# Second-pair mixer phase (`mixers2`): recurrence chains cut into per-step pieces, with the Scalar and Vector engines put under the manual schedule

A Trainium2 kernel in Tile, reviewed for correctness before it was run.

## The reference

~~~python
import math
import jax, jax.numpy as jnp
from jax import lax
import numpy as np
D_MODEL = 1024
BATCH = 1
SEQ = 2048
DEPTH = 1
HEAD_DIM = 64
CONV_WIDTH = D_MODEL // 2
CONV_GROUPS = CONV_WIDTH // HEAD_DIM
CONV_K = 3
LRU_WIDTH = D_MODEL
LRU_HEADS = LRU_WIDTH // HEAD_DIM
LRU_CONV_K = 4
LRU_C = 8.0
MIX_WIDTH = CONV_WIDTH + LRU_WIDTH
IN_COLS = 3 * CONV_WIDTH + 2 * LRU_WIDTH
D_FF = 4 * D_MODEL
EPS = 1e-6
kernel_name = "hymba_style_shortconv_rglru_block"
def rmsnorm(x, g):
    xf = x.astype(jnp.float32)
    y = xf * lax.rsqrt(jnp.mean(xf * xf, axis=-1, keepdims=True) + EPS)
    return (y * g.astype(jnp.float32)).astype(x.dtype)
def causal_dwconv(x, w):
    k_len = w.shape[0]
    s = x.shape[1]
    xp = jnp.pad(x, ((0, 0), (k_len - 1, 0), (0, 0)))
    y = w[0] * xp[:, 0:s]
    for k in range(1, k_len):
        y = y + w[k] * xp[:, k:k + s]
    return y
def block_diag_linear(x, w, b):
    bt, s, _ = x.shape
    xh = x.reshape(bt, s, LRU_HEADS, HEAD_DIM)
    y = jnp.einsum('bshi,hij->bshj', xh, w).reshape(bt, s, LRU_WIDTH)
    return y + b
def rg_lru(x, w_a, b_a, w_x, b_x, lam):
    r = jax.nn.sigmoid(block_diag_linear(x, w_a, b_a).astype(jnp.float32))
    i = jax.nn.sigmoid(block_diag_linear(x, w_x, b_x).astype(jnp.float32))
    log_a = -LRU_C * r * jax.nn.softplus(-lam.astype(jnp.float32))
    a = jnp.exp(log_a)
    mult = jnp.sqrt(-jnp.expm1(2.0 * log_a))
    bx = mult * (i * x.astype(jnp.float32))
    def combine(lhs, rhs):
        a1, b1 = lhs
        a2, b2 = rhs
        return a1 * a2, a2 * b1 + b2
    _, h = lax.associative_scan(combine, (a, bx), axis=1)
    return h.astype(x.dtype)
def setup_inputs(seed: int = 0) -> dict:
    key = jax.random.key(seed)
    ks = jax.random.split(key, 20)
    L = DEPTH
    nrm = jax.random.normal
    x = nrm(ks[0], (BATCH, SEQ, D_MODEL), jnp.float32)
    norm_mix_g = 1.0 + 0.02 * nrm(ks[1], (L, D_MODEL), jnp.float32)
    w_in = nrm(ks[2], (L, D_MODEL, IN_COLS), jnp.float32) * D_MODEL ** -0.5
    conv_w = nrm(ks[3], (L, CONV_K, CONV_WIDTH), jnp.float32) * CONV_K ** -0.5
    rnn_conv_w = nrm(ks[4], (L, LRU_CONV_K, LRU_WIDTH), jnp.float32) * LRU_CONV_K ** -0.5
    rnn_conv_b = 0.01 * nrm(ks[5], (L, LRU_WIDTH), jnp.float32)
    w_a = nrm(ks[6], (L, LRU_HEADS, HEAD_DIM, HEAD_DIM), jnp.float32) * HEAD_DIM ** -0.5
    b_a = 0.01 * nrm(ks[7], (L, LRU_WIDTH), jnp.float32)
    w_x = nrm(ks[8], (L, LRU_HEADS, HEAD_DIM, HEAD_DIM), jnp.float32) * HEAD_DIM ** -0.5
    b_x = 0.01 * nrm(ks[9], (L, LRU_WIDTH), jnp.float32)
    a_c = jax.random.uniform(ks[10], (L, LRU_WIDTH), jnp.float32, 0.9, 0.999)
    s = a_c ** (1.0 / LRU_C)
    lru_lambda = jnp.log(s) - jnp.log1p(-s)
    g_norm_conv = 1.0 + 0.02 * nrm(ks[11], (L, CONV_WIDTH), jnp.float32)
    g_norm_rnn = 1.0 + 0.02 * nrm(ks[12], (L, LRU_WIDTH), jnp.float32)
    w_out = nrm(ks[13], (L, MIX_WIDTH, D_MODEL), jnp.float32) * MIX_WIDTH ** -0.5
    norm_mlp_g = 1.0 + 0.02 * nrm(ks[14], (L, D_MODEL), jnp.float32)
    w_mlp_in = nrm(ks[15], (L, D_MODEL, D_FF), jnp.float32) * D_MODEL ** -0.5
    w_mlp_out = nrm(ks[16], (L, D_FF, D_MODEL), jnp.float32) * D_FF ** -0.5
    final_norm_g = 1.0 + 0.02 * nrm(ks[17], (D_MODEL,), jnp.float32)
    return {"x": x, "norm_mix_g": norm_mix_g, "w_in": w_in, "conv_w": conv_w,
            "rnn_conv_w": rnn_conv_w, "rnn_conv_b": rnn_conv_b,
            "w_a": w_a, "b_a": b_a, "w_x": w_x, "b_x": b_x,
            "lru_lambda": lru_lambda, "g_norm_conv": g_norm_conv,
            "g_norm_rnn": g_norm_rnn, "w_out": w_out, "norm_mlp_g": norm_mlp_g,
            "w_mlp_in": w_mlp_in, "w_mlp_out": w_mlp_out,
            "final_norm_g": final_norm_g}
def reference(x, norm_mix_g, w_in, conv_w, rnn_conv_w, rnn_conv_b, w_a, b_a,
              w_x, b_x, lru_lambda, g_norm_conv, g_norm_rnn, w_out,
              norm_mlp_g, w_mlp_in, w_mlp_out, final_norm_g):
    split_pts = [CONV_WIDTH, 2 * CONV_WIDTH, 3 * CONV_WIDTH,
                 3 * CONV_WIDTH + LRU_WIDTH]
    for l in range(DEPTH):
        h = rmsnorm(x, norm_mix_g[l])
        u = jnp.einsum('bsd,dc->bsc', h, w_in[l])
        gate_b, gate_c, v, x_r, g = jnp.split(u, split_pts, axis=-1)
        y_conv = gate_b * causal_dwconv(gate_c * v, conv_w[l])
        xr = causal_dwconv(x_r, rnn_conv_w[l]) + rnn_conv_b[l]
        y_rnn = rg_lru(xr, w_a[l], b_a[l], w_x[l], b_x[l], lru_lambda[l])
        y_rnn = y_rnn * jax.nn.gelu(g)
        y = jnp.concatenate([rmsnorm(y_conv, g_norm_conv[l]),
                             rmsnorm(y_rnn, g_norm_rnn[l])], axis=-1)
        x = x + jnp.einsum('bsc,cd->bsd', y, w_out[l])
        h = rmsnorm(x, norm_mlp_g[l])
        z = jnp.square(jax.nn.relu(jnp.einsum('bsd,df->bsf', h, w_mlp_in[l])))
        x = x + jnp.einsum('bsf,fd->bsd', z, w_mlp_out[l])
    return rmsnorm(x, final_norm_g)
_drawn_inputs = setup_inputs
def setup_inputs(seed=0):
    import zlib
    import numpy as np
    out = dict(_drawn_inputs(seed))
    spreads = {}
    factors = {'b_a': 28.086,
     'b_x': 21.869,
     'g_norm_conv': 82.129,
     'g_norm_rnn': 62.939,
     'norm_mlp_g': 13.776,
     'final_norm_g': 23.358}
    for name, (base, spread) in spreads.items():
        noise = np.random.default_rng([zlib.crc32(name.encode()), seed]).standard_normal(out[name].shape)
        drawn = base * np.exp(spread * noise) if base else spread * noise
        out[name] = __import__('jax').numpy.asarray(drawn.astype(out[name].dtype))
    for name, factor in factors.items():
        out[name] = (out[name] * factor).astype(out[name].dtype)
    return out
~~~

## The kernel before

This version passed the check below.

Parts that the change does not touch are left out, as marked.

~~~python
from contextlib import ExitStack
import concourse.bass as bass
import concourse.tile as tile
from concourse import mybir
from concourse._compat import with_exitstack
from concourse.masks import make_identity
F32 = mybir.dt.float32
F32R = mybir.dt.float32r
AF = mybir.ActivationFunctionType
ALU = mybir.AluOpType
MUL, ADD, SUB, MAX = ALU.mult, ALU.add, ALU.subtract, ALU.max
P = 128
SEQ = 2048
D = 1024
KD = D // P
TB = 512
NB = SEQ // TB
NT = TB // P
NLRU = 8
NCONV = 4
COL_B, COL_C, COL_V, COL_X, COL_G = 0, 512, 1024, 1536, 2560
DFF = 4096
NS = DFF // 512
EPS = 1e-6
TSLOTS = 27
WSLOTS = 15
WARM = 6
AHEAD = 2
OUT_AHEAD = 2
# ... lines 30 to 32 left out
IN_AHEAD = 3
SOONER = 200
PERIOD = 4
BG_FROM = 14
BG_UNITS = 24
BG_STEPS = 2
ORDER = (1, 2, 6, 5, 7, 3, 4)
def KEEP(u, n):
    return 3 <= u < n + 3
ROWS = [
# ... lines 43 to 68 left out
):
    nc = tc.nc
    V = nc.vector
# ... lines 72 to 77 left out
    cp = ctx.enter_context(tc.tile_pool(name="cp", bufs=1))
    hp = ctx.enter_context(tc.tile_pool(name="hp", bufs=2))
    tp = ctx.enter_context(tc.tile_pool(name="tp", bufs=TSLOTS))
    wp = ctx.enter_context(tc.tile_pool(name="wp", bufs=WSLOTS))
    xp = ctx.enter_context(tc.tile_pool(name="xp", bufs=3))
    sp = ctx.enter_context(tc.tile_pool(name="sp", bufs=4))
    dp = ctx.enter_context(
        tc.tile_pool(name="dp", bufs=2, space=bass.MemoryType.DRAM)
    )
    psp = ctx.enter_context(
        tc.tile_pool(name="psp", bufs=4, space=bass.MemoryType.PSUM)
    )
    elsewhere = set()
    def temp(name, shape=(P, 2, TB), dt=F32):
        if name in elsewhere:
            return wp.tile(list(shape), dt, tag="w", name=name)
        return tp.tile(list(shape), dt, tag="t", name=name)
    def wtile(name, shape, dt=F32):
        return wp.tile(list(shape), dt, tag="w", name=name)
    def psum(name, shape=(P, 2, TB)):
        return psp.tile(list(shape), F32, tag="ps", name=name)
    def wide(name, extra):
        return xp.tile([P, 2, TB + extra], F32, tag="x", name=name)
    def small(name):
        return sp.tile([P, NT], F32, tag=name, name=name)
# ... lines 103 to 114 left out
    PAIRED = 2
    UNITS = ("x0", "g0", "x1", "c0", "g1", "x2", "v0", "g2", "x3", "b0", "g3", "c1", "v1", "b1")
    COLS = dict(x=COL_X, g=COL_G, c=COL_C, v=COL_V, b=COL_B)
# ... lines 118 to 126 left out
    NU = len(UNITS) + 6
    cache = {}
    def put_by(u, tiles):
        cache[units[u][0]] = []
        for part in tiles:
            row = []
            for t in part:
                d = dp.tile(list(t.shape), F32, name="d_w")
# ... lines 135 to 140 left out
    def load_tiles(srcs, shape, name, new):
# ... lines 142 to 146 left out
        return tiles
    def split_into(hi, lo, src, lo_engine=None):
        nc.scalar.copy(hi, src)
        return (lo_engine or V).tensor_tensor(lo, src, hi.bitcast(F32), SUB).ins
# ... lines 151 to 179 left out
    def take(nm, ahead=AHEAD, lo_engine=None):
# ... lines 181 to 191 left out
        return splits.pop(u)
    def passes(s, m):
        return [(s[0], m[0]), (s[0], m[1]), (s[1], m[0])]
    def mm_cols(ps, w, h, j, lo=0, hi=TB, ks=range(KD)):
        for k in ks:
            pl = passes(w, h)
# ... lines 198 to 206 left out
    def col_unit(nm, h, ahead=AHEAD):
# ... lines 208 to 217 left out
        return ps
    def mm_rows(ps, y, w, j, t, first, final):
        pl = passes(y, w)
        for i, (ys, ws) in enumerate(pl):
# ... lines 222 to 229 left out
    ident = cp.tile([P, P], F32, name="ident")
# ... lines 231 to 233 left out
    ones_r = cp.tile([P, P], F32R, name="ones_r")
# ... lines 235 to 260 left out
    def x_half(b, t, dh):
        return xt[b, t // 2, dh][:, t % 2, :]
    def gain(src):
        g = temp("gain", (P, D))
        nc.sync.dma_start(g, src[None, :].broadcast_to([P, D]))
# ... lines 266 to 277 left out
    def keep_gates():
        for t in gates[:2]:
            d = dp.tile([P, NLRU, P], F32, name="d_gate")
# ... lines 281 to 292 left out
    prm = cp.tile([P, nrows], F32, name="prm")
# ... lines 294 to 309 left out
    warm = cp.tile([P, 1], F32, name="warm")
# ... lines 311 to 332 left out
    HALF = [slice(0, 512), slice(512, D)]
    def norm_tile(b, t, g):
# ... lines 335 to 345 left out
        return xs, root
    def squares(b, ts):
        s2 = [small("s2_%d" % i)[:, : len(ts)] for i in range(2)]
        for i in range(2):
# ... lines 350 to 379 left out
    def new_h():
        return (
            hp.tile([P, KD, TB], F32R, tag="h", name="h_hi"),
            hp.tile([P, KD, TB], F32R, tag="h", name="h_lo"),
        )
    def to_h(xs, h, t, parts=1):
        ps = psum("tps", (P, KD, P))
        for k in range(KD):
# ... lines 388 to 465 left out
    split_unit(3)
    def par(nm, i):
        return prm[:, off[nm] + i : off[nm] + i + 1]
    lam = prm[:, off["lru_lambda"] : off["lru_lambda"] + 8]
    L8 = [P, NLRU]
    sp4 = cp.tile(L8, F32, name="sp4")
    sp8 = cp.tile(L8, F32, name="sp8")
    l_neg = cp.tile(L8, F32, name="l_neg")
    l_u = cp.tile(L8, F32, name="l_u")
    def softplus_begin():
        l_abs = cp.tile(L8, F32, name="l_abs")
# ... lines 477 to 479 left out
    def softplus_end():
        l_d, l_w, l_w2, l_s = (cp.tile(L8, F32, name="l_" + n) for n in ("d", "w", "w2", "s"))
# ... lines 482 to 494 left out
    halo = cp.tile([P, NLRU, 3], F32, name="halo")
    haloc = cp.tile([P, NCONV, 2], F32, name="haloc")
    state = cp.tile([P, NLRU, 1], F32, name="state")
    nc.gpsimd.memset(halo, 0.0)
    nc.gpsimd.memset(haloc, 0.0)
    nc.gpsimd.memset(state, 0.0)
    def split_y(y, nm, c0):
        hi = temp("y_hi", dt=F32R)
        lo = temp("y_lo", dt=F32R)
# ... lines 504 to 509 left out
        return (hi, lo)
    def add_sq(acc, y, q):
        made_at["sq"] = nc.scalar.activation(q, y, AF.Square).ins
        if acc is None:
            return q
        V.tensor_add(acc, acc, q)
        return acc
    def fold(acc):
        V.tensor_add(acc[:, 0, :], acc[:, 0, :], acc[:, 1, :])
    def stats(acc, n, nm, ps=None):
        if ps is None:
            ps = psum("sps", (P, NT))
# ... lines 522 to 534 left out
    def lru_take(pr, psx, row=None):
# ... lines 536 to 543 left out
        return xr_in
    def lru_conv(pr, xr_in):
        c0 = 2 * pr
        xr = temp("xr")
# ... lines 548 to 566 left out
        return xr
    def lru_split(xr):
        xr_hl = (temp("xr_hi", dt=F32R), temp("xr_lo", dt=F32R))
        made_at["xr_lo"] = split_into(*xr_hl, xr)
        return xr_hl
    def lru_gelu(pr, h, row=None):
# ... lines 573 to 579 left out
        return s
    def lru_gates(pr, xr, xr_hl, gs):
        c0 = 2 * pr
        r = temp("r")
# ... lines 584 to 609 left out
        return r, gi, v, gs
    def lru_scan(pr, st, acc):
        c0 = 2 * pr
        r, gi, v, s = st
# ... lines 614 to 624 left out
        return (v, acc) if s is None else lru_out(v, s, acc)
    def lru_out(v, s, acc):
        V.tensor_mul(s, v, s)
        return s, add_sq(acc, s, v)
    def conv_c(pr, h, row2=None):
# ... lines 630 to 635 left out
        return gc
    def conv_v(pr, h, gc, row=None):
        c0 = 2 * pr
        psv = col_unit("v%d" % pr, h)
# ... lines 640 to 646 left out
        return u, cv[:, :, 0:TB]
    def conv_taps(c0, cv):
        u = temp("u")
        for j in range(2):
# ... lines 651 to 661 left out
        return u
    def conv_b(pr, h, acc, uq):
        u, q = uq
        psb = col_unit("b%d" % pr, h)
        V.tensor_mul(u, psb, u)
        return u, add_sq(acc, u, q)
    def spill(nm, t):
        d = dp.tile(list(t.shape), F32, name="d_" + nm)
        made_at["sp"] = nc.sync.dma_start(d, t).ins
        return d
    def refill(nm, d):
        t = temp(nm, tuple(d.shape))
        made_at["sp"] = nc.sync.dma_start(t, d).ins
        return t
    def split_new(src, new, nm, lo_engine=None):
        shape = list(src.shape)
        hi = new(nm + "_hi", shape, F32R)
# ... lines 679 to 681 left out
    class Up:
        def __init__(self, s, by_act=False):
            self.s = s
            self.by_act = by_act
# ... lines 686 to 714 left out
        def multiply(self, i, H):
# ... lines 716 to 729 left out
            for j in range(2):
                for k in range(4):
                    for n, (ws, hs) in enumerate(pl):
# ... lines 733 to 739 left out
                        )
        def drain(self, i, Z):
            def snap(ps):
                t = temp("snap")
                nc.scalar.copy(t, ps)
                return t
            def square(t):
                if self.s < 3 or self.by_act:
                    nc.scalar.activation(t, t, AF.Relu)
# ... lines 749 to 787 left out
    class Down:
        def __init__(self, s):
            self.s = s
            self.ready = {}
# ... lines 792 to 845 left out
        def multiply_last(self, after):
# ... lines 847 to 850 left out
            for t in (0, 2, 1, 3):
# ... lines 852 to 862 left out
                after(t, self.x[t // 2][:, t % 2, :])
        def drain(self, i, b):
            def add(b, dh, ps):
                for th in range(2):
                    V.tensor_add(xt[b, th, dh], ps[th], xt[b, th, dh])
# ... lines 868 to 881 left out
    class Finish:
        def __init__(self, b, dh):
            self.b, self.dh = b, dh
            self.ss = [small("fs_%d" % i) for i in range(2)]
            self.rs = small("fs_r")
        def square(self, t, dh, junk):
            nc.scalar.activation(
                junk, x_half(self.b, t, dh), AF.Square, accum_out=self.ss[dh][:, t : t + 1]
            )
        def first(self):
            self.g = gain(final_norm_g)
            self.junk = temp("sq")
# ... lines 894 to 897 left out
            V.tensor_scalar(self.ss[self.dh], self.ss[self.dh], 1.0 / D, EPS, MUL, ADD)
        def add(self, t, ps):
            dh = 1 - self.dh
            if ps is not None:
# ... lines 902 to 926 left out
        def rows(self, t0, n):
            dh = 1 - self.dh
            for t in range(t0, t0 + n):
# ... lines 930 to 936 left out
                nc.sync.dma_start(outf[r0 : r0 + P, HALF[dh]], xv)
        def tiles(self, other):
            held = []
            def end(t):
# ... lines 941 to 954 left out
    bcs = [cp.tile([P, TB], F32, name="bcs%d" % i) for i in range(2)]
    factors = {}
    nxt = {}
    def next_part(b, n, ps=None):
# ... lines 959 to 961 left out
        if n < 4:
# ... lines 963 to 971 left out
            for k in range(2):
                c = 2 * th + k
                nc.scalar.activation(
                    r[:, k], r[:, k], AF.Square, accum_out=nxt["s2"][dh][:, c : c + 1]
                )
        elif n == 4:
            nxt["rs"] = norm_rows(nxt["s2"], NT)
        elif n == 6:
            nxt["diag"] = diagonal(nxt["rs"], NT)
        elif n == 8:
            nc.scalar.copy(bcs[b == NB - 1], spread(nxt["diag"], NT, ps))
    def next_scale(b, q):
        scale_rows(xtt[b, q], 2 * q, bcs[b == NB - 1], 2)
    def next_h():
        nxt["h"] = new_h()
    def next_split(b, q, lo_engine=None):
        ks = slice(2 * q, 2 * q + 2)
        split_into(nxt["h"][0][:, ks], nxt["h"][1][:, ks], xtt[b, q], lo_engine)
    def mixers(b, h, early=None):
        def part(n):
            next_part(b + 1, n)
            if b + 1 == PAIRED:
                next_part(b + 2, n)
        accA = accB = None
        ysB, ysA = [None] * 4, [None] * 2
        row = row2 = None
        if b == 0:
            row, row2 = (row0[:, j : j + 1, :].broadcast_to([P, 2, TB]) for j in range(2))
        xr = lru_conv(0, lru_take(0, col_unit("x0", h), row))
        if early:
            early()
        xs = lru_split(xr)
        if b == 0:
            with tc.issue_after(made_at["xr_lo"]):
                split_gates(gate_raw)
                softplus_begin()
                softplus_end()
        gs = lru_gelu(0, h, row)
        x_in = lru_take(1, col_unit("x1", h), row)
        gc = conv_c(0, h, row2)
        part(0)
        part(1)
        st = lru_gates(0, xr, xs, gs)
        xr = lru_conv(1, x_in)
        ysB[0], accB = lru_scan(0, st, accB)
        xs = lru_split(xr)
        gs = lru_gelu(1, h, row)
        x_in = lru_take(2, col_unit("x2", h), row)
        part(2)
        part(3)
        u = conv_v(0, h, gc, row)
        st = lru_gates(1, xr, xs, gs)
        xr = lru_conv(2, x_in)
        ysB[1], accB = lru_scan(1, st, accB)
        xs = lru_split(xr)
        gs = lru_gelu(2, h, row)
        x_in = lru_take(3, col_unit("x3", h), row)
        part(4)
        ysA[0], accA = conv_b(0, h, accA, u)
        st = lru_gates(2, xr, xs, gs)
        xr = lru_conv(3, x_in)
        ysB[2], accB = lru_scan(2, st, accB)
        xs = lru_split(xr)
        gs = lru_gelu(3, h, row)
        gc = conv_c(1, h, row2)
        st = lru_gates(3, xr, xs, gs)
        ysB[3], accB = lru_scan(3, st, accB)
        fold(accB)
        part(6)
        load_x(b)
        yB = split_y(ysB[0], "g_norm_rnn", 0)
        u = conv_v(1, h, gc, row)
        y1 = split_y(ysB[1], "g_norm_rnn", 2)
        ysA[1], accA = conv_b(1, h, accA, u)
        return ysA, [yB, y1] + ysB[2:], accA, accB
    def conv_stats(acc):
        fold(acc)
        return stats(acc, 512, "A")
    HALVES = {
        "x0": ("x0", "x1"), "x1": ("x2", "x3"), "g0": ("g0", "g1"), "g1": ("g2", "g3"),
        "c": ("c0", "c1"), "v": ("v0", "v1"), "b": ("b0", "b1"),
    }
    PORDER = ("x0", "g0", "x1", "g1", "c", "v", "b")
    sums_of = {}
    in_mlp = []
    def prepare_sums():
        tt = V.tensor_tensor
        W = [P, 4, 256]
        def load(nm, f, k):
            t = xp.tile(W, F32, tag="x", name="w_in") if in_mlp else temp("w_in", W)
            unit = HALVES[nm][f]
            nc.sync.dma_start(t, src_col(w_in, COLS[unit[0]] + 256 * int(unit[1]))[0][k])
            return t
        def split(src):
            hi = temp("sum_hi", W, F32R)
            split_into(hi, src.bitcast(F32R), src)
            return hi
        def put(nm, i, hi, src):
            row = []
            for t in (hi.bitcast(F32), src):
                d = dp.tile(W, F32, name="d_sum")
                nc.sync.dma_start(d, t)
                row.append(d)
            sums_of[nm, i] = row
        for nm in PORDER:
            a11, a21 = load(nm, 0, 0), load(nm, 1, 0)
            yield
            a22 = load(nm, 1, 1)
            yield
            s3 = temp("s3", W)
            tt(s3, a11, a21, SUB)
            tt(a21, a21, a22, ADD)
            yield
            tt(a11, a21, a11, SUB)
            hi = split(s3)
            yield
            put(nm, 7, hi, s3)
            a12 = load(nm, 0, 1)
            hi = split(a21)
            yield
            put(nm, 5, hi, a21)
            tt(a12, a12, a11, SUB)
            yield
            hi = split(a11)
            yield
            put(nm, 6, hi, a11)
            hi = split(a12)
            yield
            put(nm, 3, hi, a12)
            yield
    def step():
        with tc.issue_after(made_at["sp"]):
            next(background, None)
    class In(Up):
        def load(self, i):
            if (self.s, i) in sums_of:
                ds = sums_of[self.s, i]
            else:
                f, k = {1: (0, 0), 2: (0, 1), 4: (1, 1)}[i]
                ds = [part[k] for part in cache[HALVES[self.s][f]]]
            row = []
            for d, nm in zip(ds, ("w_hi", "w_lo")):
                t = wtile(nm, (P, 4, 256), F32R)
                nc.sync.dma_start(t.bitcast(F32), d)
                row.append(t)
            self.ready[i] = tuple(row)
    def mixers2(b, H, rest):
        elsewhere.update(("xr", "xr_hi", "xr_lo", "r", "gi", "gc", "bq"))
        ins = {nm: In(nm) for nm in PORDER}
        seq = [(nm, i) for nm in PORDER[:2] for i in ORDER[:2]]
        seq += [(nm, i) for nm in PORDER[:2] for i in ORDER[2:]]
        seq += [(nm, i) for nm in PORDER[2:] for i in ORDER]
        last = PORDER[-1]
        x_in, begun, v_of, s_of, gc, us = {}, {}, {}, {}, {}, {}
        accA, accB = [], []
        yA = [[None] * 2 for _ in range(2)]
        yB = [[None] * 4 for _ in range(2)]
        def begin(pr, n):
            xr = lru_conv(pr, x_in.pop((pr, n)))
            with tc.issue_after(made_at["gx"]):
                begun[pr, n] = xr, lru_split(xr)
        def chain(pr, n):
            xr, xs = begun.pop((pr, n))
            st = lru_gates(pr, xr, xs, None)
            v_of[pr, n], _ = lru_scan(pr, st, None)
        def add_rows(acc, n, y, q):
            made_at["sq"] = nc.scalar.activation(q, y, AF.Square).ins
            if not acc:
                acc.append(temp("acc"))
                acc.append([False] * 2)
            a = acc[0][:, n, :]
            if acc[1][n]:
                V.tensor_add(a, a, q[:, 0, :])
                V.tensor_add(a, a, q[:, 1, :])
            else:
                V.tensor_add(a, q[:, 0, :], q[:, 1, :])
                acc[1][n] = True
        def spill_y(y):
            d = dp.tile(list(y.shape), F32, name="d_y")
            with tc.issue_after(made_at["sq"]):
                nc.scalar.dma_start(d, y)
            return d
        def out(pr, n):
            v, s = v_of.pop((pr, n)), s_of.pop((pr, n))
            V.tensor_mul(s, v, s)
            add_rows(accB, n, s, v)
            yB[n][pr] = spill_y(s)
        def with_halo(t, hal, c0, n):
            m = hal.shape[2]
            nc.scalar.copy(t[:, :, 0:m], hal[:, c0 : c0 + 2, :])
            nc.gpsimd.tensor_copy(hal[:, c0 : c0 + 2, :], t[:, :, TB : TB + m])
        def new(kind, pr, n):
            if kind == "x":
                t = x_in[pr, n] = wide("xr_in", 3)
                return t[:, :, 3:]
            if kind == "g":
                t = s_of[pr, n] = temp("s")
            elif kind == "c":
                t = gc[pr, n] = temp("gc" if n else "gc0")
            elif kind == "v":
                t = x_in[pr, n] = wide("cv", 2)
                return t[:, :, 2:]
            else:
                t = x_in[pr, n] = temp("bq")
            return t
        def complete(kind, k, f, n, t, ps):
            pr = 2 * k + f
            if kind == "x":
                if t is None:
                    t = new(kind, pr, n)
                    nc.scalar.copy(t, ps)
                with_tail = [(pr, n)] if f == 0 or n == 0 else []
                if f == 1 and n == 0:
                    with_tail.append((pr, 1))
                for key in with_tail:
                    with_halo(x_in[key], halo, 2 * pr, n)
            elif kind == "g":
                if t is None:
                    t = new(kind, pr, n)
                    nc.scalar.activation(t, ps, AF.Gelu_apprx_tanh)
                else:
                    nc.scalar.activation(t, t, AF.Gelu_apprx_tanh)
            elif kind == "c":
                if t is None:
                    nc.scalar.copy(new(kind, pr, n), ps)
            elif kind == "v":
                g = gc.pop((pr, n))
                if t is None:
                    t = new(kind, pr, n)
                    V.tensor_mul(t, ps, g)
                else:
                    V.tensor_mul(t, t, g)
                keys = [(pr, n)] if f == 0 or n == 0 else []
                if f == 1 and n == 0:
                    keys.append((pr, 1))
                for key in keys:
                    cv = x_in.pop(key)
                    with_halo(cv, haloc, 2 * pr, n)
                    us[key] = conv_taps(2 * pr, cv)
            else:
                u = us.pop((pr, n))
                if t is None:
                    t = new(kind, pr, n)
                    V.tensor_mul(u, ps, u)
                else:
                    V.tensor_mul(u, t, u)
                add_rows(accA, n, u, t)
                yA[n][pr] = spill_y(u)
        def drain(p, kind, k, i):
            part = {1: (0, 0), 2: (0, 0), 6: (0, 1), 3: (0, 1), 5: (1, 1), 7: (1, 1)}
            if i == 4:
                complete(kind, k, 1, 0, None, p.x)
                return
            f, n = part[i]
            if i in (1, 6, 5):
                p.t[f, n] = new(kind, 2 * k + f, n)
                nc.scalar.copy(p.t[f, n], p.w if i == 5 else p.x)
            else:
                t = p.t[f, n]
                V.tensor_add(t, {2: p.y if i == 2 else None, 7: p.x, 3: p.w if i == 3 else None}[i], t)
                complete(kind, k, f, n, t, None)
        todo = {}
        def at(n, fn, *args):
            todo.setdefault(min(n, len(seq) - 1), []).append((fn, *args))
        for m in range(8):
            key, first = (m // 2, m % 2), PERIOD * (m + 1)
            at(first + PERIOD, chain, *key)
            at(first, begin, *key)
            at(first + PERIOD + 2, out, *key)
        for n in range(-IN_AHEAD, len(seq)):
            m = n + IN_AHEAD
            if m < len(seq):
                ins[seq[m][0]].load(seq[m][1])
            if n < 0:
                continue
            nm, i = seq[n]
            k = int(nm[1]) if nm[0] in "xg" else 0
            p = ins[nm]
            p.multiply(i, H)
            with tc.high_priority(SOONER):
                drain(p, nm[0], k, i)
            for fn, *args in todo.get(n, ()):
                fn(*args)
            rest(n)
            if nm == last and i == 7:
                ready = [split_y(refill("y", yB[0][pr]), "g_norm_rnn", 2 * pr) for pr in range(2)]
            if nm == last and i == 3:
                load_unit(cursor[0])
                load_x(b, (0,))
            if nm == last and i == 4:
                load_x(b, (1,))
        halves = [[acc[0][:, n : n + 1, :] for n in range(2)] for acc in (accA, accB)]
        return yA, [ready + yB[0][2:], yB[1]], *halves
    def w_out_rows(b, ysB, accB, during, late=None):
        po = [psum("po") for _ in range(NT)]
        held = []
        for pr in range(4):
            w = take("oB%d" % pr, ahead=1 if pr == 1 else OUT_AHEAD)
            y = ysB[pr]
            if pr < 2:
                y2 = ysB[pr + 2]
                if b >= PAIRED:
                    y2 = refill("y", y2)
                ysB[pr + 2] = split_y(y2, "g_norm_rnn", 2 * pr + 4)
            if pr > 1:
                during(pr)
            for t in range(NT):
                if pr < 2 and t == 3:
                    held.append((y, w))
                    continue
                for j in range(2):
                    mm_rows(po[t], y, w, j, t, pr == 0 and j == 0, pr == 3 and j == 1)
            if pr == 1 and late:
                late(po[3].rearrange("p h (k q) -> p (h k) q", q=P))
            if pr == 0 and b + 1 == PAIRED:
                next_part(b + 2, 8, po[3][:, 1, :])
            if pr == 1:
                if b + 1 <= PAIRED:
                    next_part(b + 1, 8, po[3][:, 0, :])
                rB = stats(accB, D, "B", po[3][:, 1, 0:NT])
                for n, (y, w) in enumerate(held):
                    during(n)
                    for j in range(2):
                        mm_rows(po[3], y, w, j, 3, n == 0 and j == 0, False)
        for t in range(NT):
            for dh in range(2):
                xv = x_half(b, t, dh)
                V.scalar_tensor_tensor(xv, po[t][:, dh], rB[:, t : t + 1], xv, MUL, ADD)
    def turn(xs, t, r, ps=None):
        if ps is None:
            ps = psum("tps", (P, KD, P))
        for k in range(KD):
            nc.tensor.transpose(ps[:, k, :], xs[:, k // 4, k % 4 * P : (k % 4 + 1) * P], ident)
        for q in range(4):
            nc.scalar.copy(r[q][:, :, t * P : (t + 1) * P], ps[:, 2 * q : 2 * q + 2, :])
    def w_out_conv(b, ysA, rA, ahead, after, held=1, between=None):
        gmlp = gain(norm_mlp_g[0])
        ws = [take("oA0", ahead=ahead), take("oA1", ahead=0)]
        ys = [
            y if isinstance(y, tuple) else split_y(y, "g_norm_conv", 2 * pr)
            for pr, y in enumerate(ysA)
        ]
        xs = []
        for t in range(NT):
            po = psum("po")
            for pr in range(2):
                for j in range(2):
                    mm_rows(po, ys[pr], ws[pr], j, t, pr == 0 and j == 0, pr == 1 and j == 1)
            if between and t == 1:
                between()
            for dh in range(2):
                xv = x_half(b, t, dh)
                V.scalar_tensor_tensor(xv, po[:, dh], rA[:, t : t + 1], xv, MUL, ADD)
            n_xs, root = norm_tile(b, t, gmlp)
            xs.append(n_xs)
            if t % 2:
                for dh in range(2):
                    keep_x[b, t // 2, dh] = spill("x2", xt[b, t // 2, dh])
            if t and t - 1 < NT - held:
                with tc.issue_after(root):
                    after(t - 1, xs[t - 1])
        return xs
    background = prepare_sums()
    keep_x = {}
    H = {}
# ... lines 1337 to 1346 left out
    def first_operands():
        r = []
        for i in (1, 2):
            w = hp.tile([P, 2, 4, TB], F32R, tag="h", name="H%d" % i)
            operand(i, [[w[:, n, 2 * q : 2 * q + 2] for q in range(2)] for n in range(2)])
            r.append(w)
        return r
    def split_first(ws, n, src):
        i, q = n // 2, n % 2
        ks = slice(2 * q, 2 * q + 2)
        split_into(ws[i][:, 0, ks], ws[i][:, 1, ks], src)
    def other_sums(r0, r1, t2, q):
        V.tensor_tensor(r0[q], r1[q], r0[q], SUB)
        V.tensor_tensor(t2[q], r1[2 + q], r0[q], SUB)
    def later_operands(n, r0, r1, t2):
        if n == 4:
            for q in range(2):
                V.tensor_tensor(r1[q], r1[2 + q], r1[q], SUB)
            split_pair(7, r1[:2])
        if n == 5:
            split_pair(3, r1[2:])
        if n == 6:
            for q in range(2):
                V.tensor_tensor(r0[2 + q], r0[2 + q], t2[q], SUB)
            split_pair(4, r0[2:])
    for b in range(0, NB, 2):
        if b < PAIRED:
            ysA, ysB, accA, accB = mixers(b, h)
            load_xt(b + 1)
            def during(pr):
                next_scale(b + 1, pr)
                if pr == 0:
                    next_h()
                next_split(b + 1, pr)
            w_out_rows(b, ysB, accB, during)
            raw0 = [temp("raw0") for _ in range(4)]
            xs = w_out_conv(b, ysA, conv_stats(accA), 2, lambda t, xs: turn(xs, t, raw0))
            h = nxt["h"]
            h0 = []
            keep_gates()
            def early():
                turn(xs[-1], NT - 1, raw0)
                h0.extend(spill("h0", r) for r in raw0)
            ysA, ysB, accA, accB = mixers(b + 1, h, early)
        else:
            xr0, xr1, xt2 = hs["r"]
            def rest(n):
                if n == 0:
                    half_gates(0)
                    split_pair(5, xr0[:2])
                if n == 22:
                    half_gates(1)
                later_operands(n + 3, xr0, xr1, xt2)
            with tc.manual_schedule(engines={nc.tensor.engine}):
                yA2, yB2, rA2, acc2 = mixers2(b, H, rest)
            elsewhere.clear()
            ysA = []
            def during(pr):
                if pr > 1:
                    ysA.append(split_y(refill("y", yA2[0][pr - 2]), "g_norm_conv", 2 * pr - 4))
            w_out_rows(b, yB2[0], acc2[0], during)
            ysB = [refill("y", d) for d in yB2[1][:2]]
            load_x(b + 1)
            raw0 = [temp("raw0") for _ in range(4)]
            ysB = [split_y(y, "g_norm_rnn", 2 * pr) for pr, y in enumerate(ysB)] + yB2[1][2:]
            xs = w_out_conv(b, ysA, stats(rA2[0], 512, "A"), 2, lambda t, xs: turn(xs, t, raw0))
            ysA = [refill("y", d) for d in yA2[1]]
            accA, accB = rA2[1], acc2[1]
        ups = [Up(s, b < PAIRED) for s in range(NS)]
        r0 = []
        r1 = []
        def during(pr):
            if pr == 0:
                r0.extend((refill("h0", d) for d in h0) if b < PAIRED else raw0)
                r1.extend(first_operands())
            split_first(r1, pr, r0[pr])
            if pr == 3:
                ups[0].load((0,))
        late = None
        if b >= PAIRED:
            late = lambda ps, xs=xs: turn(xs[-1], NT - 1, raw0, ps)
        w_out_rows(b + 1, ysB, accB, during, late)
        rA = conv_stats(accA) if b < PAIRED else stats(accA, 512, "A")
        r1 = [temp("r1") for _ in range(4)]
        t2 = [temp("T2") for _ in range(2)]
        h56 = []
        def rest(t, xs):
            turn(xs, t, r1)
            if t == 0:
                h56.extend((new_operand(6), new_operand(5)))
            sl = slice(t * P, (t + 1) * P)
            for q in range(2):
                t1 = r0[q][:, :, sl]
# ... lines 1440 to 1443 left out
        with tc.manual_schedule(engines={nc.tensor.engine}):
            xs = w_out_conv(b + 1, ysA, rA, 1, rest, 2)
            Z = {}
            in_mlp.append(b)
            seq = [(s, i) for s in range(3) for i in ORDER[:2]]
            seq += [(s, i) for s in range(3) for i in ORDER[2:]]
            seq += [(s, i) for s in range(3, NS) for i in ORDER]
            downs = [Down(s) for s in range(NS // 2)]
            for n in range(-LEAD1, len(seq)):
                m = n + LEAD1
                if m < len(seq):
                    ups[seq[m][0]].prepare(seq[m][1])
                m = n + SUMS1
                if 0 <= m < len(seq):
                    ups[seq[m][0]].sums(seq[m][1])
                if n == -LEAD1:
                    ups[1].load((0,))
                    ups[0].load((1,))
                if n < 0:
                    continue
                s, i = seq[n]
                ups[s].multiply(i, H)
                if s == NS - 1 and i in (3, 4):
                    downs[0].prepare(1, i - 3)
                ups[s].drain(i, Z)
                if n == 0:
                    ups[2].load((0,))
                if n < 2:
                    rest(NT - 2 + n, xs[NT - 2 + n])
                if n == 4:
                    ups[1].load((1,))
                later_operands(n, r0, r1, t2)
                if b < PAIRED and BG_FROM <= n < len(seq) - 9 and i != 3:
                    step()
                if i == 3 and s == 0:
# ... lines 1479 to 1481 left out
                if s == NS - 1:
                    if i in (1, 2):
# ... lines 1484 to 1486 left out
                        downs[0].load(i - 1, hp.tile([P, 4, 2, 512], F32, tag="h", name="w2_first"))
# ... lines 1488 to 1498 left out
            more = b + 2 < NB
            seq = [(s, i, a) for s in range(NS // 2) for i in ORDER for a in range(2)]
            fetched = 5
            for n in range(-LEAD2, len(seq)):
                m = n + LEAD2
                if m < len(seq):
                    s, i, a = seq[m]
                    if m > 1:
                        downs[s].prepare(i, a)
                    if i == 1 and s:
                        downs[s].sums(a)
                    if i == 2:
                        downs[s].last_sum(a)
                for at, bb, dh in ((1, b, 1), (3, b + 1, 1), (9, b + 1, 0)):
                    if n == at:
                        for th in range(2):
                            xt[bb, th, dh] = refill("x2", keep_x[bb, th, dh])
                if n < 0:
                    continue
                while fetched < min(n + LEAD2 + 3, len(seq)):
                    s, i, a = seq[fetched]
                    downs[s].fetch(i, a, Z)
                    fetched += 1
                s, i, a = seq[n]
                end = s == NS // 2 - 1
                if not (end and i == 4):
                    downs[s].multiply(i, a)
                    if a == 1:
                        downs[s].drain(i, b)
                elif a == 1:
                    downs[s].multiply_last(ends[1].tiles(ends[0]))
                if i == 7 and s + 1 < NS // 2:
# ... lines 1531 to 1546 left out
                if end and (i, a) == (5, 0):
                    ends = [Finish(b, 0), Finish(b + 1, 1)]
                    ends[0].first()
                if end and (i, a) == (3, 1):
                    for t in range(NT):
# ... lines 1552 to 1561 left out
_INS = ["x", "w_in", "w_out", "norm_mlp_g", "w_mlp_in", "w_mlp_out", "final_norm_g",
        "x_t", "rows_t", "gate_w"]
_OUTS = [((1, 2048, 1024), "float32")]
def kernel(**inputs):
# ... lines 1566 to 1588 left out
    for name in _INS:
# ... lines 1590 to 1592 left out
        args.append(nc.dram_tensor(f"in_{name}_dram", a.shape, _mybir.dt.from_np(a.dtype), kind="ExternalInput").ap())
    for i, (shape, dtype) in enumerate(_OUTS):
        dt = _mybir.dt.from_np(_np.dtype(dtype))
        args.append(nc.dram_tensor(f"out_{i}_dram", shape, dt, kind="ExternalOutput").ap())
# ... lines 1597 to 1601 left out
~~~

## The change

The recurrence chain of each pair `pr` and half is cut into small pieces (conv, split, gates, tanh, decay, scan, times, out, add), each bound to a fixed step of the product sequence. Scalar and Vector instructions then keep the written order, as Tensor instructions already did, so PSUM drains and chain work interleave predictably. Halo copies move to GpSimd. The first `gc` tile moves to the `x` pool, and squares are added one step after they are made, so that neither engine waits long on the other.

~~~diff
--- before.py
+++ after.py
@@ -1120,23 +1120,20 @@
         ins = {nm: In(nm) for nm in PORDER}
         seq = [(nm, i) for nm in PORDER[:2] for i in ORDER[:2]]
         seq += [(nm, i) for nm in PORDER[:2] for i in ORDER[2:]]
         seq += [(nm, i) for nm in PORDER[2:] for i in ORDER]
-        last = PORDER[-1]
-        x_in, begun, v_of, s_of, gc, us = {}, {}, {}, {}, {}, {}
+        step_of = {key: n for n, key in enumerate(seq)}
+        x_in, v_of, s_of, gc, us = {}, {}, {}, {}, {}
         accA, accB = [], []
         yA = [[None] * 2 for _ in range(2)]
         yB = [[None] * 4 for _ in range(2)]
-        def begin(pr, n):
-            xr = lru_conv(pr, x_in.pop((pr, n)))
-            with tc.issue_after(made_at["gx"]):
-                begun[pr, n] = xr, lru_split(xr)
-        def chain(pr, n):
-            xr, xs = begun.pop((pr, n))
-            st = lru_gates(pr, xr, xs, None)
-            v_of[pr, n], _ = lru_scan(pr, st, None)
-        def add_rows(acc, n, y, q):
-            made_at["sq"] = nc.scalar.activation(q, y, AF.Square).ins
+        stt, ts, tt = V.scalar_tensor_tensor, V.tensor_scalar, V.tensor_tensor
+        todo = {}
+        def at(n, fn, *args):
+            todo.setdefault(min(n, len(seq) - 1), []).append((fn, *args))
+        def square(y, q):
+            return nc.scalar.activation(q, y, AF.Square).ins
+        def add_rows(acc, n, q):
             if not acc:
                 acc.append(temp("acc"))
                 acc.append([False] * 2)
             a = acc[0][:, n, :]
@@ -1147,51 +1144,148 @@
                 V.tensor_add(a, q[:, 0, :], q[:, 1, :])
                 acc[1][n] = True
         def spill_y(y):
             d = dp.tile(list(y.shape), F32, name="d_y")
-            with tc.issue_after(made_at["sq"]):
-                nc.scalar.dma_start(d, y)
+            nc.scalar.dma_start(d, y)
             return d
-        def out(pr, n):
-            v, s = v_of.pop((pr, n)), s_of.pop((pr, n))
-            V.tensor_mul(s, v, s)
-            add_rows(accB, n, s, v)
-            yB[n][pr] = spill_y(s)
+        class Chain:
+            def __init__(self, pr, n):
+                self.key, self.c0 = (pr, n), 2 * pr
+            def conv(self, j):
+                src = x_in[self.key] if j == 0 else x_in.pop(self.key)
+                if j == 0:
+                    self.xr = temp("xr")
+                c = self.c0 + j
+                o = self.xr[:, j, :]
+                ts(o, src[:, j, 0:TB], par("rnn_conv_w", c), par("rnn_conv_b", c), MUL, ADD)
+                for k in range(1, 4):
+                    stt(o, src[:, j, k : k + TB], par("rnn_conv_w", 8 * k + c), o, MUL, ADD)
+            def split(self):
+                self.hl = lru_split(self.xr)
+            def gates(self, j):
+                if j == 0:
+                    self.r, self.gi = temp("r"), temp("gi")
+                c = self.c0 + j
+                ps = psum("psri")
+                heads = (slice(0, 64), slice(64, P))
+                for i, (ws, xsrc) in enumerate(passes(gates[:2], self.hl)):
+                    for e, own in enumerate(heads):
+                        nc.tensor.matmul(
+                            ps[:, e, :],
+                            ws[own, c - gates[2], :],
+                            xsrc[own, j, :],
+                            start=i == 0,
+                            stop=i == 2,
+                        )
+                for e, own in enumerate(heads):
+                    other = heads[1 - e]
+                    nc.scalar.activation(
+                        self.r[own, j, :], ps[own, e, :], AF.Sigmoid, bias=par("b_a", c)[own]
+                    )
+                    nc.scalar.activation(
+                        self.gi[own, j, :], ps[other, e, :], AF.Sigmoid,
+                        bias=par("b_x_swapped", c)[other],
+                    )
+            def tanh(self):
+                self.v = temp("v")
+                for j in range(2):
+                    c = self.c0 + j
+                    nc.scalar.activation(
+                        self.v[:, j, :], self.r[:, j, :], AF.Tanh, scale=sp4[:, c : c + 1]
+                    )
+                V.tensor_mul(self.gi, self.gi, self.xr)
+            def decay(self):
+                r, v = self.r, self.v
+                for j in range(2):
+                    c = self.c0 + j
+                    nc.scalar.activation(r[:, j, :], r[:, j, :], AF.Exp, scale=sp8[:, c : c + 1])
+                stt(v, r, 1.0, v, ADD, MUL)
+                ts(r, v, 1.0, None, ADD)
+                stt(v, v, 2.0, v, ADD, MUL)
+            def scan(self):
+                v, c0 = self.v, self.c0
+                nc.scalar.activation(v, v, AF.Sqrt, scale=-1.0)
+                V.tensor_mul(self.gi, self.gi, v)
+                for j in range(2):
+                    V.tensor_tensor_scan(
+                        v[:, j, :], self.r[:, j, :], self.gi[:, j, :], state[:, c0 + j, :], MUL, ADD
+                    )
+                nc.gpsimd.tensor_copy(state[:, c0 : c0 + 2, :], v[:, :, TB - 1 : TB])
+                v_of[self.key] = v
+            def times(self):
+                s, v = s_of[self.key], v_of[self.key]
+                V.tensor_mul(s, v, s)
+            def out(self):
+                pr, n = self.key
+                s, v = s_of.pop(self.key), v_of[self.key]
+                square(s, v)
+                yB[n][pr] = spill_y(s)
+            def add(self):
+                add_rows(accB, self.key[1], v_of.pop(self.key))
+        chains = [Chain(m // 2, m % 2) for m in range(8)]
+        for at_n in range(PERIOD, PERIOD * 11):
+            m, phase = divmod(at_n, PERIOD)
+            def put(m, name, *args):
+                if 0 <= m < len(chains):
+                    at(at_n, getattr(chains[m], name), *args)
+            if phase == 0:
+                put(m - 3, "times")
+                put(m - 1, "conv", 0)
+                if m in (4, 5):
+                    put(m - 1, "conv", 1)
+                put(m - 2, "gates", 0)
+                put(m - 3, "out")
+            elif phase == 1:
+                put(m - 3, "add")
+                if m not in (4, 5):
+                    put(m - 1, "conv", 1)
+                put(m - 2, "gates", 1)
+                put(m - 2, "tanh")
+            elif phase == 2:
+                put(m - 2, "decay")
+            else:
+                put(m - 1, "split")
+                put(m - 2, "scan")
+        def gelu(key):
+            nc.scalar.activation(s_of[key], s_of[key], AF.Gelu_apprx_tanh)
+        for n, key in ((4, (0, 0)), (14, (0, 1)), (14, (1, 1)), (27, (2, 0)), (30, (2, 1)), (30, (3, 1))):
+            at(n, gelu, key)
         def with_halo(t, hal, c0, n):
             m = hal.shape[2]
-            nc.scalar.copy(t[:, :, 0:m], hal[:, c0 : c0 + 2, :])
+            nc.gpsimd.tensor_copy(t[:, :, 0:m], hal[:, c0 : c0 + 2, :])
             nc.gpsimd.tensor_copy(hal[:, c0 : c0 + 2, :], t[:, :, TB : TB + m])
         def new(kind, pr, n):
             if kind == "x":
                 t = x_in[pr, n] = wide("xr_in", 3)
                 return t[:, :, 3:]
             if kind == "g":
                 t = s_of[pr, n] = temp("s")
             elif kind == "c":
-                t = gc[pr, n] = temp("gc" if n else "gc0")
+                if (pr, n) == (0, 0):
+                    t = gc[pr, n] = wide("gc_x", 0)
+                else:
+                    t = gc[pr, n] = temp("gc" if n else "gc0")
             elif kind == "v":
                 t = x_in[pr, n] = wide("cv", 2)
                 return t[:, :, 2:]
             else:
                 t = x_in[pr, n] = temp("bq")
             return t
-        def complete(kind, k, f, n, t, ps):
+        def complete(at_n, kind, k, f, n, t, ps):
             pr = 2 * k + f
+            keys = [(pr, n)] if f == 0 or n == 0 else []
+            if f == 1 and n == 0:
+                keys.append((pr, 1))
             if kind == "x":
                 if t is None:
                     t = new(kind, pr, n)
                     nc.scalar.copy(t, ps)
-                with_tail = [(pr, n)] if f == 0 or n == 0 else []
-                if f == 1 and n == 0:
-                    with_tail.append((pr, 1))
-                for key in with_tail:
+                for key in keys:
                     with_halo(x_in[key], halo, 2 * pr, n)
             elif kind == "g":
                 if t is None:
                     t = new(kind, pr, n)
                     nc.scalar.activation(t, ps, AF.Gelu_apprx_tanh)
-                else:
-                    nc.scalar.activation(t, t, AF.Gelu_apprx_tanh)
             elif kind == "c":
                 if t is None:
                     nc.scalar.copy(new(kind, pr, n), ps)
             elif kind == "v":
@@ -1200,45 +1294,38 @@
                     t = new(kind, pr, n)
                     V.tensor_mul(t, ps, g)
                 else:
                     V.tensor_mul(t, t, g)
-                keys = [(pr, n)] if f == 0 or n == 0 else []
-                if f == 1 and n == 0:
-                    keys.append((pr, 1))
                 for key in keys:
                     cv = x_in.pop(key)
                     with_halo(cv, haloc, 2 * pr, n)
-                    us[key] = conv_taps(2 * pr, cv)
+                    def taps(key=key, cv=cv):
+                        us[key] = conv_taps(2 * pr, cv)
+                    todo.setdefault(at_n, []).append((taps,))
             else:
                 u = us.pop((pr, n))
                 if t is None:
                     t = new(kind, pr, n)
                     V.tensor_mul(u, ps, u)
                 else:
                     V.tensor_mul(u, t, u)
-                add_rows(accA, n, u, t)
+                square(u, t)
                 yA[n][pr] = spill_y(u)
-        def drain(p, kind, k, i):
+                at(at_n + 1, add_rows, accA, n, t)
+        def drain(at_n, p, kind, k, i):
             part = {1: (0, 0), 2: (0, 0), 6: (0, 1), 3: (0, 1), 5: (1, 1), 7: (1, 1)}
             if i == 4:
-                complete(kind, k, 1, 0, None, p.x)
+                complete(at_n, kind, k, 1, 0, None, p.x)
                 return
             f, n = part[i]
             if i in (1, 6, 5):
                 p.t[f, n] = new(kind, 2 * k + f, n)
                 nc.scalar.copy(p.t[f, n], p.w if i == 5 else p.x)
             else:
                 t = p.t[f, n]
                 V.tensor_add(t, {2: p.y if i == 2 else None, 7: p.x, 3: p.w if i == 3 else None}[i], t)
-                complete(kind, k, f, n, t, None)
-        todo = {}
-        def at(n, fn, *args):
-            todo.setdefault(min(n, len(seq) - 1), []).append((fn, *args))
-        for m in range(8):
-            key, first = (m // 2, m % 2), PERIOD * (m + 1)
-            at(first + PERIOD, chain, *key)
-            at(first, begin, *key)
-            at(first + PERIOD + 2, out, *key)
+                complete(at_n, kind, k, f, n, t, None)
+        last = PORDER[-1]
         for n in range(-IN_AHEAD, len(seq)):
             m = n + IN_AHEAD
             if m < len(seq):
                 ins[seq[m][0]].load(seq[m][1])
@@ -1247,13 +1334,15 @@
             nm, i = seq[n]
             k = int(nm[1]) if nm[0] in "xg" else 0
             p = ins[nm]
             p.multiply(i, H)
-            with tc.high_priority(SOONER):
-                drain(p, nm[0], k, i)
-            for fn, *args in todo.get(n, ()):
+            drain(n, p, nm[0], k, i)
+            pieces = todo.pop(n, [])
+            for fn, *args in pieces:
                 fn(*args)
             rest(n)
+            for fn, *args in todo.pop(n, ()):
+                fn(*args)
             if nm == last and i == 7:
                 ready = [split_y(refill("y", yB[0][pr]), "g_norm_rnn", 2 * pr) for pr in range(2)]
             if nm == last and i == 3:
                 load_unit(cursor[0])
@@ -1396,9 +1485,11 @@
                     split_pair(5, xr0[:2])
                 if n == 22:
                     half_gates(1)
                 later_operands(n + 3, xr0, xr1, xt2)
-            with tc.manual_schedule(engines={nc.tensor.engine}):
+            with tc.manual_schedule(
+                engines={nc.tensor.engine, nc.scalar.engine, nc.vector.engine}
+            ):
                 yA2, yB2, rA2, acc2 = mixers2(b, H, rest)
             elsewhere.clear()
             ysA = []
             def during(pr):
~~~

## The check

The check is the build for the chip, then a run in the instruction-level simulator with its race detector on. The run must end, and the outputs must be finite and agree with the reference within bounds. The ways it can end:

A. it passes
B. a data race: two accesses to the same memory (SBUF, PSUM or DRAM) that nothing orders, a PSUM bank conflict among them
C. a semaphore race: a wait that different increments can meet, or an increment or clear that is not ordered with a wait and can change what the wait sees
D. deadlock or hang: instructions wait on each other for ever, whether the build finds the cycle, the simulator stops, or the run times out
E. NaN or inf turns up in an output or on the way
F. wrong values: finite, but they differ from the reference by more than the check allows
G. a read of memory that was never written or still holds another tile's data, or an access out of bounds
H. the build refuses the kernel: no space, an operand or instruction that the hardware rules do not allow, or a check of the builder such as low-precision accumulation
I. the chip stops the program with an error

## The review, before the run

The main risk is a slot deadlock. With PE, ACT and DVE all in program order, a first write that waits for a slot freed only by a later instruction of its own engine never runs. `seq` has 49 steps: x0/g0 at 0–13, x1 14–20, g1 21–27, c 28–34, v 35–41, b 42–48. Chain c runs conv from 4c+4, split at 4c+7, gates at 4c+8 and 4c+9, scan at 4c+11, out at 4c+12 and add at 4c+13.

**`x` tag, 3 slots.**
- Steps 5, 8, 16, 17 and 28 each reach exactly three live tiles. Every earlier tile was released by a conv at a previous step.
- At step 20, `drain` makes xr_in(3,0) while (2,0), (2,1) and (3,1) are live. The ACT copy waits for chain 4's conv, which comes later in the code but on DVE.
- DVE reaches that conv after only `times` of chain 2, which needs ACT work from steps 13 and 19. `if m in (4, 5)` puts both conv halves in that step. This is a wait, not a cycle.

**`w` tag, 15 slots.**
- Four weight pairs are live before `multiply`, three after. A chain adds at most six tiles: two xr, hi, lo, r and gi. The two `gc` tiles of half 1 add two more over steps 30–40.
- After step 32 the count is 6+8=14. At step 33 the load for step 36 would make 16, so its second tile waits for `multiply` of step 33.
- That multiply's weights are already loaded, so PE advances. Step 37 reaches 15.

**`t` tag, 27 slots.**
- If operands 3–7 hold 20 slots, the chain tiles peak at six. At step 24 these are s11, s20, s21, s31, acc and v3; at step 27 they are s20, s21, s31, s30, acc and v4.
- The older code also peaked at six, at steps 28 and 34. `wide("gc_x", 0)` avoids a seventh at step 28.
- This place deserves the least trust. The operand and half-gate allocations are not shown, and at step 24 s11 is freed only by ACT's later square and spill.

**PSUM, 4 tiles of two banks.** From step 9 on, x, y or w, and one or two `psri` tiles are live. Each is drained in the same step by engines in matching order. The two gate groups sit in different banks, `ps[:, e, :]`, so their `start` flags do not clear each other.

**Availability.**
- x parts finish at 1, 7, 8 (both pr=1 halves), 15, 19 and 20, before conv at 4, 8, 12, 16, 20, 24, 28 and 32.
- Gelu runs at 4, 14, 14, 27, 30 and 30, or directly from PSUM for pairs 1 and 3 of half 0. Each precedes `times` at 12 to 40.
- `half_gates(1)` at 22 falls between chain 3's last gates (21) and chain 4's first (24).
- Taps are made at 36, 40 and 41; `us.pop` comes at 43, 46, 47 and 48.
- `x_in` keys are reused by v and b only after every matching x tile is popped.

**Todo lists.** Entries added by `drain` land before `todo.pop(n, [])`. The add for step 49 is clamped to 48 and still runs. `put` is called at once, so its closure over `at_n` is right. Inside `Chain.gates`, the name `gates` means the outer list, since class names are not visible in methods.

**Ordering of data.** GpSimd writes the halo columns and `state`, and Tile tracks both. The halo order (0,0), (0,1), then (1,0), (1,1) is preserved, and so is the scan order. `square(s, v)` overwrites v after `times` and after the state copy. Dropping `issue_after` removes only scheduling edges.

**Numerics.** With v=tanh(log_a/2) and r=exp(log_a), (r+1)v is a−1, then r=a, and (v+2)v is a²−1. `Sqrt` with scale −1 gives the multiplier. The conv taps index `8 * k + c` from the oldest sample.

**Uninitialised reads and operands.** Each wide tile is filled by its halo and data. GpSimd touches SBUF only, and each DVE instruction has at most one PSUM tensor.

Chances: A 78%, B 2%, C 1%, D 11%, E 1%, F 3%, G 1%, H 2%, I 1%.

Forecast: A.

## The result

The version passed the check. It also gave the right result on a Trainium2 chip.

## An earlier try

An earlier version of this change deadlocked:

~~~text
DeadlockException: Deadlock detected!
Tile xr_in_9496 (needed by I-9498, InstTensorCopy from kernel.py::1246) is waiting for a slot of tag 'x' of pool 'xp' (bufs=3); all of that tag's slots are held by xr_in_9241, xr_in_9319, xr_in_9376.
Tile up_9580 (needed by I-9581, InstMatmult from kernel.py::733) is waiting for a slot of tag 'ps' of pool 'psp' (bufs=4); all of that tag's slots are held by psri_9504, psri_9557, up_9216, up_9528.
If the tiles on a line above must be live at the same time, raise bufs= for their tag or give some of them another tag.
  line 1680, in kernel: with _tile.TileContext(nc) as tc:
~~~

From that version to this one:

~~~diff
--- before.py
+++ after.py
@@ -1205,44 +1205,52 @@
                 v, c0 = self.v, self.c0
                 nc.scalar.activation(v, v, AF.Sqrt, scale=-1.0)
                 V.tensor_mul(self.gi, self.gi, v)
                 for j in range(2):
                     V.tensor_tensor_scan(
                         v[:, j, :], self.r[:, j, :], self.gi[:, j, :], state[:, c0 + j, :], MUL, ADD
                     )
                 nc.gpsimd.tensor_copy(state[:, c0 : c0 + 2, :], v[:, :, TB - 1 : TB])
                 v_of[self.key] = v
+            def times(self):
+                s, v = s_of[self.key], v_of[self.key]
+                V.tensor_mul(s, v, s)
             def out(self):
                 pr, n = self.key
                 s, v = s_of.pop(self.key), v_of[self.key]
-                V.tensor_mul(s, v, s)
                 square(s, v)
                 yB[n][pr] = spill_y(s)
             def add(self):
                 add_rows(accB, self.key[1], v_of.pop(self.key))
         chains = [Chain(m // 2, m % 2) for m in range(8)]
-        for m, ch in enumerate(chains):
-            c = PERIOD * (m + 2)
-            for n, fn, *args in (
-                (c - 4, ch.conv, 0),
-                (c - 4 if m == 3 else c - 3, ch.conv, 1),
-                (c + 1, ch.gates, 1),
-                (c + 1, ch.tanh),
-                (c + 2, ch.decay),
-                (c + 5, ch.add),
-            ):
-                at(n, fn, *args)
-        for m, ch in enumerate(chains):
-            c = PERIOD * (m + 2)
-            todo.setdefault(c, []).insert(0, (ch.gates, 0))
-            todo.setdefault(c - 1, []).insert(0, (ch.split,))
-            at(c + 3, ch.scan)
-            todo.setdefault(c + 4, []).insert(1, (ch.out,))
+        for at_n in range(PERIOD, PERIOD * 11):
+            m, phase = divmod(at_n, PERIOD)
+            def put(m, name, *args):
+                if 0 <= m < len(chains):
+                    at(at_n, getattr(chains[m], name), *args)
+            if phase == 0:
+                put(m - 3, "times")
+                put(m - 1, "conv", 0)
+                if m in (4, 5):
+                    put(m - 1, "conv", 1)
+                put(m - 2, "gates", 0)
+                put(m - 3, "out")
+            elif phase == 1:
+                put(m - 3, "add")
+                if m not in (4, 5):
+                    put(m - 1, "conv", 1)
+                put(m - 2, "gates", 1)
+                put(m - 2, "tanh")
+            elif phase == 2:
+                put(m - 2, "decay")
+            else:
+                put(m - 1, "split")
+                put(m - 2, "scan")
         def gelu(key):
             nc.scalar.activation(s_of[key], s_of[key], AF.Gelu_apprx_tanh)
         for n, key in ((4, (0, 0)), (14, (0, 1)), (14, (1, 1)), (27, (2, 0)), (30, (2, 1)), (30, (3, 1))):
             at(n, gelu, key)
         def with_halo(t, hal, c0, n):
             m = hal.shape[2]
             nc.gpsimd.tensor_copy(t[:, :, 0:m], hal[:, c0 : c0 + 2, :])
             nc.gpsimd.tensor_copy(hal[:, c0 : c0 + 2, :], t[:, :, TB : TB + m])
         def new(kind, pr, n):
~~~

## Why

The tight place that the evidence shows is the three-slot `x` tag at step 20, and the earlier try shows what breaks it.

**The cycle in the earlier try.** Each product takes 24 matmuls. Counting them with the loads and pieces around them reproduces the printed numbers:
- `up_9216` is `p.x` of x1, made at step 14, and `xr_in_9241` is tile (2,0).
- `xr_in_9319` and `xr_in_9376` are (2,1) and (3,1), from steps 16 and 17.
- `xr_in_9496` is (3,0), made at step 20 by `nc.scalar.copy(t, ps)` and the halo copy I-9498.
- `psri_9504` is chain 3's first gate tile at step 20, and `psri_9557` is its second at step 21.

In code order the waiter comes first. At step 20 Scalar's copy into (3,0) needs a slot. The earliest holder to go is (2,0), whose last reader is chain 4's `conv(1)`. That version placed it at `c - 3`, which is step 21, on Vector. Ahead of it on Vector, also at step 21, stood chain 2's `add`. That reads the result of `square(s, v)` from chain 2's `out` at step 20.

That square is a Scalar instruction behind the copy. So Scalar's copy waited for Vector's `conv(1)`, Vector's `add` waited for Scalar's square, and the square waited behind the copy. Chain 3's `tensor_mul(self.gi, self.gi, self.xr)` was a second block, since it needs sigmoids behind the same copy.

The PSUM line follows from this. The two `psri` tiles wait for those sigmoids, and `up_9216` waits for the stuck copy itself. With `up_9528` from step 21, all four slots are taken when the tensor engine reaches step 22.

**Why this version holds.** `if m in (4, 5)` with `put(m - 1, "conv", 1)` gives chain 4 both convolutions at step 20. Vector's order there is `times` of chain 2, `conv(0)`, `conv(1)`. `times` needs `scan` from step 19 and a gelu from step 13. The convolutions read a tile filled at steps 14 and 15. None needs Scalar work later than the copy, so the slot comes free while Scalar waits.

For the copy at step 17 the same `if` ends chain 3's convolutions at step 16, as `c - 4 if m == 3` already did in the earlier try. By reading (not run), placing that `conv(1)` at step 17 would only have been a wait in this version's order, where `conv(1)` stands before `tanh`: `add` of chain 1 needs a square from step 16, which precedes Scalar's step-17 copy. In the earlier try's order chain 2's multiply, which needs sigmoids behind that copy, would have stood ahead of it.

For the other chains, at phase 1, `conv(1)` now stands before `tanh`, so it no longer waits behind the multiply that needs new sigmoids.

**Other places.**
- `gc_x` takes an `x` slot at step 28, beside (3,0) and (3,1). Tile (2,1) was released by the convolutions at 24 and 25.
- Each gate tile puts its two groups in different banks through `ps[:, e, :]`, so neither `start` clears the other's bits.
- With v=tanh(log_a/2) and r=exp(log_a), `stt(v, r, 1.0, v, ADD, MUL)` gives a−1 and `stt(v, v, 2.0, v, ADD, MUL)` gives a²−1.
- Data order between engines, GpSimd halo copies included, comes from Tile's tracked dependencies, not from the dropped `issue_after`.

**Not settled.** Splitting `times` from `out` and rebuilding the todo order came in the same diff. By reading, the old multiply in `out` was not part of this cycle; whether moving chain 4's `conv(1)` alone would have been enough was not run. How close the `t` and `w` tags come to their limits is not shown either, only that the build found no deadlock.

## On a chip

The chip run reported above gave the right result, so the evidence raises no question about values for the inputs that were run. The Trainium skill's PSUM page says colliding accesses by two engines to one bank and quadrant raise an error on the chip. Here that order rests on Tile's dependencies, and the check, which counts a PSUM bank conflict as a data race, found none. Nothing shown says whether the new order is faster.

## The review in hindsight

The review was right, and the step that decided it was the trace of step 20: "DVE reaches that conv after only `times` of chain 2, which needs ACT work from steps 13 and 19." That is the place where the earlier try deadlocked, and the review tied it to `if m in (4, 5)`. It compared the Scalar work that Vector needs with the position of the waiting copy, which is what tells a wait from a cycle.

Its "least trust" in the `t` tag concerned allocations that are not printed, and the result does not say how near that tag came to its limit; the cycle shown in the earlier try ran through the `x` tag. One weakness remains. The review did not say how narrow the margin was: one step later, `add` of chain 2 stands ahead of the convolution on Vector and needs a square that follows the copy on Scalar. The printed placements of `add` and `out` allowed that to be worked out.

## What to carry to other kernels

When several engines are put under a fixed program order, check every first write that may wait for a slot: find the last accesses of the tile to be freed, and list what their engines must run before them. If any of that needs, directly or through other engines or other slots, the waiting write or an instruction placed after it on the waiter's engine, and no other slot of the tag can come free, it is a deadlock. If none does, that path is only a wait, and the other tags and engines still have to be checked. Do this for each half of a split operation, because moving one half by a single step can close the cycle. A full PSUM pool in the deadlock report may be a result and not the cause, so order the named tiles in the code first.
